# A change to a kernel

A Trainium2 kernel in Tile for eight cores. Each change is traced through the code before it is run; then its result is given, and at the end why.

## The inputs

From the reference program:

~~~python
D_MODEL = 1024
BATCH = 1
SEQ = 512
DEPTH = 2
EPS = 1e-6
D_FF = 2816
RET_HEADS = 4
RET_DK = 128
RET_DV = 256
RET_QK = RET_HEADS * RET_DK
RET_V = RET_HEADS * RET_DV
RET_CHUNK = 128
ROPE_BASE = 10000.0
DIL_CONFIGS = ((128, 1), (512, 4), (2048, 16))
DIL_HEADS_PER_GROUP = 4
DIL_HEADS = DIL_HEADS_PER_GROUP * len(DIL_CONFIGS)
DIL_DH = 128
DIL_WIDTH = DIL_HEADS * DIL_DH
DIL_OUT = DIL_HEADS_PER_GROUP * DIL_DH
N_BUCKETS = 32
MAX_DISTANCE = 1024
NEG = -1e30
IN_SIZES = (RET_QK, RET_QK, RET_V, RET_V, DIL_WIDTH, DIL_WIDTH, DIL_WIDTH, D_MODEL, D_MODEL)
IN_WIDTH = sum(IN_SIZES)
IN_SPLITS = tuple(int(s) for s in np.cumsum(IN_SIZES)[:-1])
kernel_name = "hybrid_retention_dilated_macaron_encoder"
_drawn_inputs = setup_float32
def setup_float32(seed: int = 0) -> dict:
    key = jax.random.key(0)
    ks = jax.random.split(key, 24)
    f32 = jnp.float32
    nrm = lambda k, shape, fan_in: jax.random.normal(k, shape, f32) * (fan_in ** -0.5)
    gain = lambda k, shape: 1.0 + 0.02 * jax.random.normal(k, shape, f32)
    decay_exp = (5.0 + jnp.arange(RET_HEADS, dtype=f32))[None, None, :] + \
        0.25 * jax.random.uniform(ks[9], (DEPTH, 2, RET_HEADS), f32)
    return {
        "x": jax.random.normal(ks[0], (BATCH, SEQ, D_MODEL), f32),
        "rel_bias": 0.2 * jax.random.normal(ks[1], (N_BUCKETS, DIL_HEADS), f32),
        "norm_ffn1": gain(ks[2], (DEPTH, D_MODEL)),
        "ffn1_gate": nrm(ks[3], (DEPTH, D_MODEL, D_FF), D_MODEL),
        "ffn1_up": nrm(ks[4], (DEPTH, D_MODEL, D_FF), D_MODEL),
        "ffn1_down": nrm(ks[5], (DEPTH, D_FF, D_MODEL), D_FF),
        "norm_mix": gain(ks[6], (DEPTH, D_MODEL)),
        "w_in": nrm(ks[7], (DEPTH, D_MODEL, IN_WIDTH), D_MODEL),
        "b_gate": 0.02 * jax.random.normal(ks[8], (DEPTH, 2 * D_MODEL), f32),
        "ret_decay_exp": decay_exp,
        "ret_norm": gain(ks[10], (DEPTH, RET_V)),
        "w_ret_o": nrm(ks[11], (DEPTH, RET_V, D_MODEL), RET_V),
        "dil_q_norm": gain(ks[12], (DEPTH, DIL_DH)),
        "dil_k_norm": gain(ks[13], (DEPTH, DIL_DH)),
        "w_dil_o": nrm(ks[14], (DEPTH, DIL_OUT, D_MODEL), DIL_OUT),
        "w_out": nrm(ks[15], (DEPTH, D_MODEL, D_MODEL), D_MODEL),
        "norm_ffn2": gain(ks[16], (DEPTH, D_MODEL)),
        "ffn2_gate": nrm(ks[17], (DEPTH, D_MODEL, D_FF), D_MODEL),
        "ffn2_up": nrm(ks[18], (DEPTH, D_MODEL, D_FF), D_MODEL),
        "ffn2_down": nrm(ks[19], (DEPTH, D_FF, D_MODEL), D_FF),
    }
def setup_float32(seed=0):
    import zlib
    import numpy as np
    out = dict(_drawn_inputs(seed))
    spreads = {}
    factors = {'rel_bias': 3.463,
     'norm_ffn1': 3.932,
     'norm_mix': 2.862,
     'b_gate': 8.0,
     'ret_norm': 6.281,
     'dil_q_norm': 8.0,
     'dil_k_norm': 8.0,
     'norm_ffn2': 5.128}
    for name, (base, spread) in spreads.items():
        noise = np.random.default_rng([zlib.crc32(name.encode()), seed]).standard_normal(out[name].shape)
        drawn = base * np.exp(spread * noise) if base else spread * noise
        out[name] = __import__('jax').numpy.asarray(drawn.astype(out[name].dtype))
    for name, factor in factors.items():
        out[name] = (out[name] * factor).astype(out[name].dtype)
    return out
def setup_inputs():
    return {k: jnp.asarray(v).astype(jnp.bfloat16) for k, v in setup_float32(0).items()}
~~~

## The kernel

This version passes the check below. Parts that the changes do not touch are left out, as marked.

~~~python
import math
import numpy as np
import ml_dtypes
import concourse.bass as bass
from concourse.replica_groups import get_hbm_peer
from concourse import mybir
BF = mybir.dt.bfloat16
HF = mybir.dt.float16
F32 = mybir.dt.float32
AF = mybir.ActivationFunctionType
OP = mybir.AluOpType
AX = mybir.AxisListType
PSUM = bass.MemoryType.PSUM
# ... lines 14 to 17 left out
L = 2
FT = [(0, 128), (128, 128), (256, 96)]
CV, CK, CC, CA, CB, CD, CGA, CGB = 0, 320, 448, 576, 704, 832, 960, 1088
# ... lines 21 to 34 left out
def _t5_bucket(rel):
    nb, max_exact = 16, 8
    ret = np.where(rel > 0, nb, 0)
# ... lines 38 to 42 left out
def _consts():
# ... lines 44 to 46 left out
    hot = np.zeros((2, 35, 7 * 255), np.float32)
# ... lines 48 to 60 left out
    rot = np.zeros((128, 128), np.float32)
# ... lines 62 to 70 left out
    eye = np.eye(128, dtype=np.float32)
    return dict(hot=hot.astype(bf), cs=cs, rot=rot.astype(np.float16), delta=delta.reshape(2, 128, 1024).astype(np.float16), eye32=eye, eyeh=eye.astype(np.float16), eye=eye.astype(bf), flip=eye[::-1].astype(bf))
def kernel(tc, ins, outs):
    nc = tc.nc
    V, S, T, G, SP = nc.vector, nc.scalar, nc.tensor, nc.gpsimd, nc.sync
    E = mybir.EngineType
    S.preload_act_table_set("natural_log_exp_and_others")
    C = {k: nc.inline_tensor(v, name="c_" + k) for k, v in _consts().items()}
# ... lines 79 to 81 left out
    sh = nc.s_assert_within(SP.snap(spid >> 1), 0, 3, skip_runtime_bounds_check_because="rank is below 8")
    gpid = G.snap(G.partition_id())
    gh = nc.s_assert_within(G.snap(gpid >> 1), 0, 3, skip_runtime_bounds_check_because="rank is below 8")
    gj = G.snap(gpid & 1, min_val=0, max_val=1)
    vj = V.snap(V.partition_id() & 1, min_val=0, max_val=1)
    from contextlib import ExitStack
    with ExitStack() as es:
        def pool(name, bufs=1, space=None):
            kw = {} if space is None else {"space": space}
            return es.enter_context(tc.tile_pool(name=name, bufs=bufs, **kw))
        cp = pool("const")
        wp = pool("w")
        ap1 = pool("act1")
# ... lines 95 to 103 stand in the diff
        g1r = ap1.tile([128, 1024], BF, name="g1r", tag="ZD")
        S.dma_start(out=g1r[:], in_=ins["norm_ffn1"][0].partition_broadcast(128))
        xt = []
        xr = ins["x"][0].rearrange("(i r) d -> r i d", r=4)
        for r in range(4):
# ... lines 109 to 132 stand in the diff
        V.memset(gnb[:], 0.0)
        def ld(key, src, n):
            c = ld.c
            for l in range(L):
                GC[key, l] = c + l * (n // L)
            G.dma_start(out=gnb[:, c:c + n], in_=src)
            ld.c += n
        ld.c = 0
        for nm in ("norm_mix", "norm_ffn2", "norm_ffn1"):
# ... lines 142 to 159 stand in the diff
        for qb in range(2):
            G.dma_start(out=cso[:, :, 128 * qb:128 * qb + 128], in_=C["cs"][:, :, bass.ds(gj * 128 + 256 * qb, 128)])
        def gcol(nm, l, d=0):
            c = GC[nm, l] + d
            return gn[:, c:c + 1]
        queue = []
        def wload(out, in_):
            one = SP.dma_start(out=out, in_=in_)
            if len(queue) >= AHEAD:
                tc.add_manual_dep(one.ins, queue[-AHEAD].name, mybir.DependencyInfo(mybir.DependencyClass.Sync, mybir.DependencyReason.DATA), reason="few weight loads in flight")
            queue.append(one.ins)
        def load_ffn(l, w):
            wg = wp.tile([128, 8, 352], BF, name=f"wg{w}_{l}", tag=f"wg{w}")
            wu = wp.tile([128, 8, 352], BF, name=f"wu{w}_{l}", tag=f"wu{w}")
            wd = wp.tile([128, 8, 3, 128], BF, name=f"wd{w}_{l}", tag=f"wd{w}")
            gs = ins[f"ffn{w}_gate"][l].rearrange("(k p) f -> p k f", p=128)
            us = ins[f"ffn{w}_up"][l].rearrange("(k p) f -> p k f", p=128)
# ... lines 177 to 180 left out
            ds = ins[f"ffn{w}_down"][l]
            ds = ds.rearrange("(r f) d -> f r d", r=8)
            for m, (o, n) in enumerate(FT):
                wload(wd[0:n, :, m, :], ds[o:o + n, :, :])
            return wg, wu, wd
        def load_mix(l):
            wm = wp.tile([128, 8, WMC], BF, name=f"wm_{l}", tag="wm")
            ws = ins["w_in"][l].rearrange("(k p) c -> p k c", p=128)
            def ld(dst, n, src):
# ... lines 190 to 222 left out
        STT = []
        for hf in range(2):
# ... lines 225 to 231 left out
        XN = ap2.tile([128, 2, 8, 256], HF, name="XN0", tag="XN")
        fb = ap1.tile([3, 1785], BF, name="fb", tag="OAR")
        gp = dr.tile([3, 1785], BF, name="gp")
        def bias_rows():
            for i in range(4):
                w = min(510, 1785 - 510 * i)
                pb = mm(f"pb{i}")
                T.matmul(pb[0:3, 0:w], lhsT=rbl[:], rhs=hot[:, 510 * i:510 * i + w], start=True, stop=True)
                V.tensor_copy(fb[:, 510 * i:510 * i + w], pb[0:3, 0:w])
# ... lines 241 to 269 left out
        bt0 = cp.tile([128, 2, 512], BF, name="bt0")
# ... lines 271 to 286 left out
        def setup_bias_tiles():
            SP.dma_start(out=gp[:], in_=fb[:])
            gpa = gp[:]
            for qb in range(2):
                SP.dma_start(out=bt0[:, qb, :].rearrange("p (a b) -> p a b", a=4),
                            in_=bass.AP(gpa.tensor, gpa.offset + (2 - 2 * qb) * 255, [[1, 128], [255, 4], [1, 128]]))
            for g in range(2):
                SP.dma_start(out=bt12[:, 128 * g:128 * g + 128],
                            in_=bass.AP(gpa.tensor, gpa.offset + (1 + g) * 1785 + 6 * 255, [[1, 128], [1, 128]]))
        def setup_decay(l, c):
            t1 = ap1.tile([128, 512], F32, name="dt1", tag="eg")
            t2 = ap1.tile([128, 512], F32, name="dt2", tag="tm")
            dc = dl[:, 512 * c:512 * c + 512]
            V.tensor_scalar(t1[:], dc, 0.0, lg[:, 2 * l:2 * l + 1], OP.max, OP.mult)
            V.tensor_scalar(t2[:], dc, 0.0, lgn[:, 2 * l + 1:2 * l + 2], OP.min, OP.mult)
            V.tensor_tensor(t1[:], t1[:], t2[:], OP.add)
            S.activation(DT[l][:, 2 * c:2 * c + 2, :], t1[:].rearrange("p (a b) -> p a b", a=2), AF.Exp, bias=kst[:])
# ... lines 304 to 307 left out
        class Exchange:
# ... lines 309 to 311 left out
            def send(self, out, in_, pat="R p f -> S p R f", acquire=None):
                sem = self.cc.sems[self.i]
                self.i += 1
                inc = self.cc.remote_dma_broadcast_einops(out, in_, remote_sem=sem, repeat=pat)
                self.cc.wait_inc(sem, inc, acquire=[out if acquire is None else acquire])
            def pair(self, sends, acquire):
# ... lines 318 to 322 left out
                    for there, here in sends(arm.logical % 2):
                        self.cc.remote_dma(there, here, remote_sem=sem, pid=peer.peer_pid, routing_id=peer.peer_routing_id, dma_engine_mask=peer.peer_dma_mask)
                self.cc.wait_inc(sem, 16 * n, acquire=acquire)
        def sigmoid(dst, src, nbias=None):
            if nbias is None:
                S.activation(dst, src, AF.Exp, scale=-1.0)
            else:
                S.activation(dst, src, AF.Exp, bias=nbias, scale=-1.0)
            S.activation(dst, dst, AF.Ln, bias=onet[0:dst.shape[0], :])
# ... lines 332 to 344 stand in the diff
            return H
        def newXN():
            return ap2.tile([128, 2, 8, 256], HF, name=f"XN{uid()}", tag="XN")
        class Scale:
            def __init__(self):
                self.L = ap2.tile([128, 512], F32, name="L")
                self.R = ap2.tile([128, 512], F32, name="R")
                self.q = ap2.tile([128, 512], F32, name="q")
        def scale0():
            sc0 = Scale()
            lp = mm("lp")
            for r in range(4):
                dg = ap3.tile([128, 128], F32, name="dg", tag="e")
                V.tensor_scalar(dg[:], eye32[:], lc0[:, r:r + 1], None, OP.mult)
                T.matmul(lp[:, 128 * r:128 * r + 128], lhsT=of32[:], rhs=dg[:], start=True, stop=True)
            V.tensor_copy(sc0.L[:], lp[:])
            S.activation(sc0.R[:], sc0.L[:], AF.Exp, scale=-0.5)
            return sc0
        class Norm:
            def __init__(self, ex, gain, XNn, prev):
                self.ex, self.gain, self.XNn, self.prev = ex, gain, XNn, prev
                self.new = Scale()
                self.sq = {}
            def send(self, hf):
                c = slice(256 * hf, 256 * hf + 256)
                pl = ap1.tile([128, 256], HF, name=f"pl{uid()}", tag=f"pl{hf}")
                V.scalar_tensor_tensor(pl[:], xres[:, c], self.gain, self.prev.R[:, c], OP.mult, OP.mult)
                self.ex.send(self.XNn[:, hf], pl[:])
            def square(self, hf):
                sq = self.sq[hf] = ap2.tile([128, 256], BF, name="nsq")
                S.activation(sq[:], xres[:, 256 * hf:256 * hf + 256], AF.Square)
            def stats(self, hf):
                st = mm("st")
                T.matmul(st[:, 0:256], lhsT=o1[:], rhs=self.sq[hf][:], start=True, stop=True)
                row = ap2.tile([1, 256], F32, name="row")
                V.tensor_copy(row[:], st[0:1, 0:256])
                self.ex.send(STT[hf][0:8, :], row[:], "R p f -> S (R p) f", acquire=STT[hf][:])
            def apply(self, hf):
                c = slice(256 * hf, 256 * hf + 256)
                rp = mm("rp")
                T.matmul(rp[:, 0:256], lhsT=of32[:], rhs=STT[hf][:], start=True, stop=True)
                S.activation(self.new.L[:, c], rp[:, 0:256], AF.Ln, bias=epst[:], scale=1.0 / 1024)
# ... lines 387 to 393 stand in the diff
                for k in range(8):
                    T.matmul(gu[0:n, 0:256], lhsT=wg[:, k, o:o + n], rhs=XN[:, hf, k, :], start=k == 0, stop=k == 7)
            def up(gu, m, hf):
                o, n = FT[m]
                for k in range(8):
                    T.matmul(gu[0:n, 256:512], lhsT=wu[:, k, o:o + n], rhs=XN[:, hf, k, :], start=k == 0, stop=k == 7)
            with ExitStack() as st:
                if before:
                    gu00 = mm("gu")
                    gate(gu00, 0, 0)
                    before.apply(0)
                    up(gu00, 0, 0)
                    before.stats(1)
                HA = [[ap1.tile([128, 8, 256], HF, name=f"HA{uid()}", tag=f"HA{hf}{m}") for m in range(3)] for hf in range(2)]
                shared = [HA[hf][m][:] for hf in range(2) for m in range(3)]
                if FA is None:
                    ex = Exchange(st, shared + [STT[0][:], STT[1][:], XNn[:, 0], XNn[:, 1]], 10)
# ... lines 411 to 416 stand in the diff
                        for k in range(8):
                            for m, (o, n) in enumerate(FT):
                                T.matmul(gus[m][0:n, 0:256], lhsT=wg[:, k, o:o + n], rhs=XN[:, hf, k, :], start=k == 0, stop=k == 7, skip_group_check=True)
                                T.matmul(gus[m][0:n, 256:512], lhsT=wu[:, k, o:o + n], rhs=XN[:, hf, k, :], start=False, stop=k == 7, skip_group_check=True)
                    for m, (o, n) in enumerate(FT):
                        if first and hf == 0:
                            gu = gus[m]
                        elif (hf, m) == (0, 0):
                            gu = gu00
                        else:
                            gu = mm("gu")
                            gate(gu, m, hf)
# ... lines 429 to 449 stand in the diff
                            T.matmul(dps[hf][:, 0:256], lhsT=wd[0:n, r, m, :], rhs=HA[hf][m][0:n, r, :], start=m == 0 and r == 0, stop=m == 2 and r == 7)
# ... lines 451 to 456 stand in the diff
                    nx.send(0)
                    nx.square(0)
                    down(1, (0,))
                    nx.stats(0)
                    down(1, (1, 2))
                    resid(1)
# ... lines 463 to 470 stand in the diff
                    resid(0)
                    down(1, (0, 1))
                    final(ex, FA, 0)
                    down(1, (2,))
                    resid(1)
                    final(ex, FA, 1)
        ovw = outs[0][0].rearrange("(i r) d -> r i d", r=4)
        def final(ex, FA, hf):
            pf = mm("pf")
            for b in range(2):
                T.transpose(pf[:, 128 * b:128 * b + 128], xres[:, 256 * hf + 128 * b:256 * hf + 128 * b + 128], eye32[:])
            fo = ap1.tile([128, 2, 128], BF, name=f"fo{hf}")
            V.tensor_copy(fo[:].rearrange("p a b -> p (a b)"), pf[:, 0:256])
            ex.send(FA[hf][:], fo[:], "R p b f -> S p b R f")
            for b in range(2):
                SP.dma_start(out=ovw[2 * hf + b], in_=FA[hf][:, b, :, :].rearrange("p r f -> p (r f)"))
        def mix(l, XN, w, gain, XNn, before):
            wm, wro, wdo, wo = w
            with ExitStack() as st:
                q = before.new.q
                pa, pb, pk, pc = [mm(n) for n in ("pa", "pb", "pk", "pc")]
                def proj(ps, col, X):
                    for k in range(8):
                        T.matmul(ps, lhsT=wm[:, k, col:col + 128], rhs=X[:, k, :], start=k == 0, stop=k == 7, skip_group_check=True)
                qc = ap1.tile([128, 4], F32, name="qc")
                def vrv(b):
# ... lines 497 to 502 stand in the diff
                    for b in range(2):
                        T.matmul(qp[:, b:b + 1], lhsT=q[:, 256 * hf + 128 * b:256 * hf + 128 * b + 128], rhs=m32[:], start=True, stop=True)
                    V.tensor_copy(qc[:, 2 * hf:2 * hf + 2], qp[:, 0:2])
                def put(dst, src, eng):
                    if eng is S:
                        S.activation(dst, src, AF.Copy)
                    else:
                        V.tensor_copy(dst, src)
# ... lines 511 to 516 left out
                proj(pa[:, 0:256], CA, XN[:, 0])
                before.apply(0)
                proj(pb[:, 0:256], CB, XN[:, 0])
                before.stats(1)
                OAR = [ap1.tile([128, 8, 2, 128], HF, name=f"OAR{qb}", tag=["OAR", "HA10"][qb]) for qb in range(2)]
                OAD = [ap1.tile([128, 8, 128], HF, name=f"OAD{qb}", tag=["OAD", "HA01"][qb]) for qb in range(2)]
                MA = [ap1.tile([128, 8, 256], HF, name=f"MA{jj}", tag=["HA11", "HA12"][jj]) for jj in range(2)]
                ZK = ap1.tile([128, 2, 512], HF, name="ZK")
                ZC = ap1.tile([128, 2, 2, 256], HF, name="ZC")
                ZAB = ap1.tile([128, 2, 2, 2, 256], HF, name="ZAB")
                ZD = ap1.tile([128, 2, 2, 256], HF, name="ZD")
                VE = ap1.tile([128, 2, 4, 320], HF, name="VE", tag="XO")
                ex = Exchange(st, [a[:] for a in OAR + OAD + MA + [ZK, ZC, ZAB, ZD, VE]] + [STT[0][:], STT[1][:], XNn[:, 0], XNn[:, 1]], 14)
# ... lines 530 to 544 stand in the diff
                V.tensor_tensor(ZK[:, bass.ds(vj, 1), :].squeeze(1), pk[:], q[:], OP.mult)
                proj(pc[:, 256:512], CC, XN[:, 1])
                put(places(ZC[:, bass.ds(aj, 1)].squeeze(1)), blocks(pc[:]), S)
                ex.pair(lambda j: [(ZK[:, j, :], ZK[:, j, :]), (ZC[:, j, 1 - j, :], ZC[:, j, 1 - j, :])], [ZK[:], ZC[:]])
                RK = ap1.tile([128, 512], HF, name="RK")
                K0 = ap1.tile([128, 512], HF, name="K0")
                RQ = ap1.tile([128, 256], HF, name="RQ")
                OQK = ap1.tile([128, 5, 256], HF, name="OQK")
                QK = ap1.tile([128, 5, 256], HF, name="QK")
# ... lines 554 to 557 left out
                t4 = ap1.tile([128, 256], HF, name="rt4")
                sq1 = ap1.tile([128, 1280], BF, name="sq1")
                sq0 = ap1.tile([128, 512], BF, name="sq0")
                rr0 = ap1.tile([128, 768], F32, name="rr0", tag="eg")
                rr1 = ap1.tile([128, 1024], F32, name="rr1", tag="HA00")
                oqk = OQK[:].rearrange("p a b -> p (a b)")
                qk = QK[:].rearrange("p a b -> p (a b)")
                def mine(dst, src, n=()):
                    f = qo[:]
# ... lines 567 to 577 stand in the diff
                    T.matmul(msx[:], lhsT=o128[:], rhs=sq1[:, 256 + 512 * x:768 + 512 * x], start=True, stop=True)
                    S.activation(rr1[:, 512 * x:512 * x + 512], msx[:], AF.Ln, bias=epst[:])
                S.activation(rr1[:], rr1[:], AF.Exp, scale=-0.5)
                mine(RQ0[:], ZC[:, 0, bass.ds(vj, 1), :].squeeze(1))
                mine(OQK[:, 0, :], ZC[:, 1, bass.ds(vj, 1), :].squeeze(1))
                jq = mm("jq")
                T.matmul(jq[:], lhsT=roth[:], rhs=ZK[:, 0, :], start=True, stop=True)
                jq2 = mm("jq2")
                T.matmul(jq2[:, 0:256], lhsT=roth[:], rhs=RQ0[:], start=True, stop=True)
                V.tensor_tensor(sq0[:], ZK[:, 1, :], ZK[:, 1, :], OP.mult)
                V.tensor_tensor(sq1[:, 0:256], oqk[:, 0:256], oqk[:, 0:256], OP.mult)
                V.tensor_tensor(t1[:], ZK[:, 0, :], cs[:, 0, :], OP.mult)
                V.tensor_tensor(t3[:], RQ0[:], cso[:, 0, :], OP.mult)
                V.tensor_tensor(t2[:], jq[:], cs[:, 1, :], OP.mult)
                V.tensor_tensor(t4[:], jq2[:, 0:256], cso[:, 1, :], OP.mult)
                V.tensor_tensor(RK[:], t1[:], t2[:], OP.add)
                V.tensor_tensor(RQ[:], t3[:], t4[:], OP.add)
                pd = mm("pd")
                proj(pd[:, 0:256], CD, XN[:, 0])
                ms0 = mm("ms0")
                T.matmul(ms0[:], lhsT=o128[:], rhs=sq0[:], start=True, stop=True)
                ms1 = mm("ms1")
                T.matmul(ms1[:, 0:256], lhsT=o128[:], rhs=sq1[:, 0:256], start=True, stop=True)
                S.activation(rr0[:, 0:512], ms0[:], AF.Ln, bias=epst[:])
                S.activation(rr0[:, 512:768], ms1[:, 0:256], AF.Ln, bias=epst[:])
                S.activation(rr0[:], rr0[:], AF.Exp, scale=-0.5)
                proj(pd[:, 256:512], CD, XN[:, 1])
                put(places(ZD[:, bass.ds(aj, 1)].squeeze(1)), blocks(pd[:]), S)
                ex.pair(lambda j: [(ZD[:, j, 1 - j, :], ZD[:, j, 1 - j, :])], [ZD[:]])
                PT = ap1.tile([128, 4, 256], BF, name="PT")
                for i in range(2):
                    sp = mm("sp")
                    for kk in range(2):
                        kb = 2 * i + kk
                        T.matmul(sp[:, 256 * kk:256 * kk + 256], lhsT=RK[:, 128 * kb:128 * kb + 128], rhs=RQ[:], start=True, stop=True)
                    V.tensor_tensor(PT[:, 2 * i:2 * i + 2, :], sp[:].rearrange("p (a b) -> p a b", a=2), DT[l][:, 2 * i:2 * i + 2, :], OP.mult)
                V.scalar_tensor_tensor(qk[:, 256:768], oqk[:, 256:768], gcol("dil_q_norm", l), rr1[:, 0:512], OP.mult, OP.mult)
                V.scalar_tensor_tensor(qk[:, 768:1280], oqk[:, 768:1280], gcol("dil_k_norm", l), rr1[:, 512:1024], OP.mult, OP.mult)
                V.scalar_tensor_tensor(K0[:], ZK[:, 1, :], gcol("dil_k_norm", l), rr0[:, 0:512], OP.mult, OP.mult)
                V.scalar_tensor_tensor(qk[:, 0:256], oqk[:, 0:256], gcol("dil_q_norm", l), rr0[:, 512:768], OP.mult, OP.mult)
                EG = ap1.tile([128, 2, 2, 256], F32, name="EG", tag="HA02")
                def gates(hf, pg):
                    proj(pg[:, 0:256], CGA, XN[:, hf])
                    proj(pg[:, 256:512], CGB, XN[:, hf])
                def gmul(hf, pg):
                    z = ap2.tile([128, 512], F32, name="z")
                    V.tensor_tensor(z[:].rearrange("p (a b) -> p a b", a=2), pg[:].rearrange("p (a b) -> p a b", a=2), both(q[:, 256 * hf:256 * hf + 256]), OP.mult)
                    return z
                def gsig(hf, z):
                    e = EG[:, hf].rearrange("p a b -> p (a b)")
                    for d in range(2):
# ... lines 629 to 636 stand in the diff
                        T.matmul(ro[:, 256 * d:256 * d + 256], lhsT=VE[:, d, kb, 0:128], rhs=PT[:, kb, :], start=kb == 0, stop=kb == 3)
                rsq = ap1.tile([128, 512], BF, name="rsq")
                S.activation(rsq[:], ro[:], AF.Square)
                RG = ap1.tile([128, 2, 256], HF, name="RG")
# ... lines 641 to 650 stand in the diff
                    T.matmul(s12[:, b:b + 256], lhsT=flip[:], rhs=bt12[:], start=True, stop=False, skip_group_check=True)
                    for g in range(2):
# ... lines 653 to 666 stand in the diff
                prs, dgs = [], []
                def soft(qb):
                    pr = ap2.tile([128, 768], HF, name="pr")
                    den = ap2.tile([128, 2], F32, name="den")
                    S.activation(pr[:, 0:512], s0[qb][:], AF.Exp, bias=nms[qb][:], accum_out=den[:, 0:1])
                    S.activation(pr[:, 512:768], s12[:, 256 * qb:256 * qb + 256], AF.Exp, bias=nms[qb][:], accum_out=den[:, 1:2])
                    prs.append(pr)
                    dgs.append(den)
                def soft2(qb):
                    den = dgs[qb]
                    V.tensor_tensor(den[:, 0:1], den[:, 0:1], den[:, 1:2], OP.add)
                    V.reciprocal(den[:, 0:1], den[:, 0:1])
                    dg = ap2.tile([128, 128], HF, name="dgh")
                    V.tensor_scalar(dg[:], eyeh[:], den[:, 0:1], None, OP.mult)
                    dgs[qb] = dg
                def pv_(qb):
                    pts = ap2.tile([128, 6, 128], HF, name="pts")
                    for c in range(2):
                        ptp = mm("ptp")
                        for i in range(3):
                            T.matmul(ptp[:, 128 * i:128 * i + 128], lhsT=prs[qb][:, 384 * c + 128 * i:384 * c + 128 * i + 128], rhs=dgs[qb][:], start=True, stop=True)
                        put(pts[:, 3 * c:3 * c + 3, :].rearrange("p a b -> p (a b)"), ptp[:, 0:384], S if c == 0 else V)
                    return pts
                def ov_(qb, pts):
                    ov = mm("ov")
                    for i in range(6):
                        lv = V0[:, i, :] if i < 4 else V12[:, i - 4, qb, :]
                        T.matmul(ov[:, 0:128], lhsT=lv, rhs=pts[:, i, :], start=i == 0, stop=i == 5)
                    V.tensor_copy(OBD[:, 128 * qb:128 * qb + 128], ov[:, 0:128])
# ... lines 696 to 733 stand in the diff
                    V.tensor_tensor(tm[:], EG[:, jj], py[jj][:].rearrange("p (a b) -> p a b", a=2), OP.mult)
# ... lines 735 to 740 stand in the diff
                        T.matmul(pw[jj][:, 0:256], lhsT=wo[:, k, :], rhs=MA[jj][:, k, :], start=k == 0, stop=k == 7)
                    xs = xres[:, 256 * jj:256 * jj + 256]
                    V.tensor_tensor(xs, xs, pw[jj][:, 0:256], OP.add)
                out(0)
                nx.send(0)
                nx.square(0)
                out(1)
                nx.stats(0)
                nx.send(1)
                nx.square(1)
                return nx
        nx = None
        for l in range(L):
            XM = newXN()
            nx = ffn(XN, wf1, gcol("norm_mix", l), XM, nx, first=l == 0)
            if l == 0:
                wf2 = load_ffn(0, 2)
            if l + 1 < L:
                wf1 = load_ffn(l + 1, 1)
            X2 = newXN()
            nx = mix(l, XM, wmix, gcol("norm_ffn2", l), X2, nx)
# ... lines 762 to 768 stand in the diff
                ffn(X2, wf2, None, None, nx, FA=FA)
~~~

## The check

Each version is built for the chip and then run in the instruction-level simulator with its race detector on. The run must end, and the outputs must be finite and agree with the reference within bounds. A version can fail by a data race, a semaphore race, a deadlock, NaN or inf, wrong values, a read of memory that it has not written, or a refusal by the build. The simulator fills memory that was never written with NaN and refuses most reads of bytes that still belong to an earlier tile. Tile gives a tile its slot at its first write; tiles of one tag take their slots in the order in which the code first writes them, while other ready work may be reordered; a deadlock over slots is found when the kernel is built. The race detector takes semaphore waits and drains, with what follows from them, as order. Queue order serves between TensorE's matmuls and transposes, except in the row-tile case below; on another engine it does not order a compute instruction's write after an earlier compute instruction's read, whatever the distance. It also counts as data races, when nothing orders them, two engines on one PSUM bank and 32-partition quadrant, reads included; two matmuls from different row tiles of one tiling mode into one bank and quadrant; and two Pool instructions in which different Q7 cores both read or both write the same 16 partitions, the cores being counted from each operand's start partition. A wait on an engine's compute instruction covers its earlier compute instructions. Most reads of SBUF or PSUM bytes last written under another tensor's name are refused, padding included.

## Change 1, to the kernel above

~~~diff
--- before.py
+++ after.py
@@ -95,9 +95,12 @@
         ap2 = pool("act2", 2)
         ap3 = pool("act3", 3)
         dr = pool("dram", 1, DRAM)
-        pm = pool("pm", 8, PSUM)
+        pm = pool("pm", 6, PSUM)
+        pd_ = pool("pd", 2, PSUM)
         def mm(name, shape=(128, 512)):
             return pm.tile(list(shape), F32, name=name, tag="mm")
+        def mm2(name):
+            return pd_.tile([128, 512], F32, name=name, tag="m2")
         es.enter_context(tc.manual_schedule(engines={E.PE, E.Activation, E.DVE, E.SP}))
         eyeh = cp.tile([128, 128], HF, name="eyeh")
         S.dma_start(out=eyeh[:], in_=C["eyeh"][:, :])
@@ -109,24 +112,16 @@
             a = ap1.tile([128, 1024], BF, name=f"xt{r}", tag=["tm", "OQK", "PT", "ZK"][r])
             SP.dma_start(out=a[:], in_=xr[r])
             xt.append(a)
-        rbl = cp.tile([35, 3], BF, name="rbl")
-        G.dma_start(out=rbl[:], in_=C["eye"][93:128, 125:128])
-        hot = ap1.tile([35, 1785], BF, name="hot", tag="XO")
-        G.dma_start(out=hot[:], in_=C["hot"][bass.ds(gj, 1), :, :].squeeze(0))
-        G.dma_start(out=rbl[0:32, :], in_=ins["rel_bias"].rearrange("b (g h) -> b g h", h=4)[:, :, bass.ds(gh, 1)].squeeze(2))
-        de = cp.tile([128, 4], BF, name="de")
-        for l in range(L):
-            for d in range(2):
-                G.dma_start(out=de[:, 2 * l + d:2 * l + d + 1], in_=ins["ret_decay_exp"][l, d, bass.ds(gh, 1)].partition_broadcast(128))
+        eye32 = cp.tile([128, 128], F32, name="eye32")
+        S.dma_start(out=eye32[:], in_=C["eye32"][:, :])
         eye = cp.tile([128, 128], BF, name="eye")
-        G.dma_start(out=eye[:], in_=C["eye"][:, :])
+        S.dma_start(out=eye[:], in_=C["eye"][:, :])
         flip = cp.tile([128, 128], BF, name="flip")
-        G.dma_start(out=flip[:], in_=C["flip"][:, :])
-        eye32 = cp.tile([128, 128], F32, name="eye32")
-        G.dma_start(out=eye32[:], in_=C["eye32"][:, :])
+        S.dma_start(out=flip[:], in_=C["flip"][:, :])
+        roth = cp.tile([128, 128], HF, name="rot")
+        S.dma_start(out=roth[:], in_=C["rot"][:, :])
         xc = ap1.tile([128, 4, 128], BF, name="xc", tag="ZC")
-        for r in range(4):
-            G.dma_start(out=xc[:, r, :], in_=xr[r][:, bass.ds(gpid * 128, 128)])
+        G.dma_start(out=xc[:], in_=ins["x"][0].rearrange("(i r) d -> i r d", r=4)[:, :, bass.ds(gpid * 128, 128)])
         gn = cp.tile([128, 32], F32, name="gn")
         gnb = cp.tile([128, 32], BF, name="gnb")
         GC = {}
@@ -142,18 +137,21 @@
             ld(nm, ins[nm][:, bass.ds(gpid * 128, 128)].rearrange("l p -> p l"), 2)
         for nm in ("dil_q_norm", "dil_k_norm"):
             ld(nm, ins[nm].rearrange("l p -> p l"), 2)
-        for l in range(L):
-            GC["ret", l] = ld.c
-            G.dma_start(out=gnb[:, ld.c:ld.c + 2], in_=ins["ret_norm"].rearrange("l (h d p) -> l h p d", h=4, d=2)[l, bass.ds(gh, 1)].squeeze(0))
-            ld.c += 2
-        for l in range(L):
-            GC["b", l] = ld.c
-            G.dma_start(out=gnb[:, ld.c:ld.c + 2], in_=ins["b_gate"].rearrange("l (d c p) -> l c p d", d=2, c=8)[l, bass.ds(gpid, 1)].squeeze(0))
-            ld.c += 2
+        for key, src in (("ret", ins["ret_norm"].rearrange("l (h d p) -> h p l d", h=4, d=2)[bass.ds(gh, 1)].squeeze(0)),
+                         ("b", ins["b_gate"].rearrange("l (d c p) -> c p l d", d=2, c=8)[bass.ds(gpid, 1)].squeeze(0))):
+            for l in range(L):
+                GC[key, l] = ld.c + 2 * l
+            G.dma_start(out=gnb[:, ld.c:ld.c + 4].rearrange("p (l d) -> p l d", l=2), in_=src)
+            ld.c += 4
+        de = cp.tile([128, 4], BF, name="de")
+        G.dma_start(out=de[:].rearrange("p (l d) -> p l d", l=2), in_=ins["ret_decay_exp"][:, :, bass.ds(gh, 1)].squeeze(2).partition_broadcast(128))
         dl = ap1.tile([128, 1024], HF, name="dl", tag="OAD")
         G.dma_start(out=dl[:], in_=C["delta"][bass.ds(gj, 1), :, :].squeeze(0))
-        roth = cp.tile([128, 128], HF, name="rot")
-        G.dma_start(out=roth[:], in_=C["rot"][:, :])
+        rbl = cp.tile([35, 3], BF, name="rbl")
+        G.dma_start(out=rbl[:], in_=C["eye"][93:128, 125:128])
+        hot = ap1.tile([35, 1785], BF, name="hot", tag="XO")
+        G.dma_start(out=hot[:], in_=C["hot"][bass.ds(gj, 1), :, :].squeeze(0))
+        G.dma_start(out=rbl[0:32, :], in_=ins["rel_bias"].rearrange("b (g h) -> b g h", h=4)[:, :, bass.ds(gh, 1)].squeeze(2))
         cs = cp.tile([128, 2, 512], HF, name="cs")
         G.dma_start(out=cs[:], in_=C["cs"][:, :, :])
         cso = cp.tile([128, 2, 256], HF, name="cso")
@@ -332,13 +330,15 @@
             S.activation(dst, dst, AF.Exp, scale=-1.0)
         def both(q):
             return q.unsqueeze(1).to_broadcast([q.shape[0], 2, 256])
-        def hidden(gu, n, hf, m, scale):
+        def hidden(gu, n, hf, scale):
             if scale is not None:
                 z = ap2.tile([128, 512], F32, name="z")
                 V.tensor_tensor(z[0:n, :].rearrange("p (a b) -> p a b", a=2), gu[0:n, :].rearrange("p (a b) -> p a b", a=2), both(scale.q[0:n, 256 * hf:256 * hf + 256]), OP.mult)
                 gu = z
             e = ap3.tile([128, 256], F32, name="e")
             sigmoid(e[0:n, :], gu[0:n, 0:256])
+            return gu, e
+        def hidden2(gu, e, n, hf, m):
             V.tensor_tensor(e[0:n, :], e[0:n, :], gu[0:n, 0:256], OP.mult)
             H = ap1.tile([128, 256], HF, name=f"H{uid()}", tag=f"H{hf}{m}")
             V.scalar_tensor_tensor(H[0:n, :], e[0:n, :], 1.0 / 64, gu[0:n, 256:512], OP.mult, OP.mult)
@@ -387,7 +387,7 @@
                 V.tensor_tensor(self.new.q[:, c], self.new.L[:, c], self.prev.L[:, c], OP.subtract)
                 S.activation(self.new.q[:, c], self.new.q[:, c], AF.Exp, scale=-0.5)
                 S.activation(self.new.R[:, c], self.new.L[:, c], AF.Exp, scale=-0.5)
-        def ffn(XN, w, gain, XNn, before, first=False, FA=None):
+        def ffn(XN, w, gain, XNn, before, first=False, FA=None, late=None):
             wg, wu, wd = w
             def gate(gu, m, hf):
                 o, n = FT[m]
@@ -411,6 +411,11 @@
                     nx = Norm(ex, gain, XNn, before.new if before else None)
                 else:
                     ex = Exchange(st, shared + [f[:] for f in FA], 8)
+                todo = []
+                def finish():
+                    hf, m, n, (gu, e) = todo.pop(0)
+                    H = hidden2(gu, e, n, hf, m)
+                    ex.send(HA[hf][m][0:n], H[0:n, :], acquire=HA[hf][m][:])
                 for hf in range(2):
                     if first and hf == 0:
                         gus = [mm("gu") for _ in range(3)]
@@ -429,21 +434,21 @@
                             up(gu, m, hf)
                             if (hf, m) == (0, 2):
                                 before.apply(1)
-                        H = hidden(gu, n, hf, m, before.new if before else None)
-                        ex.send(HA[hf][m][0:n], H[0:n, :], acquire=HA[hf][m][:])
+                        todo.append((hf, m, n, hidden(gu, n, hf, before.new if before else None)))
+                        if len(todo) > 1:
+                            finish()
                         if first and hf == 1:
                             if m == 0:
                                 setup_xres()
                                 setup_small()
                                 nx.prev = scale0()
-                                bias_rows()
-                                setup_bias_tiles()
                             else:
                                 setup_decay(0, m - 1)
+                finish()
                 dps = [None, None]
                 def down(hf, ms):
                     if dps[hf] is None:
-                        dps[hf] = mm("dps")
+                        dps[hf] = mm2("dps")
                     for m in ms:
                         o, n = FT[m]
                         for r in range(8):
@@ -451,6 +456,8 @@
                 def resid(hf):
                     xs = xres[:, 256 * hf:256 * hf + 256]
                     V.scalar_tensor_tensor(xs, dps[hf][:, 0:256], 32.0, xs, OP.mult, OP.add)
+                if late is not None:
+                    late()
                 if FA is None:
                     down(0, (0, 1, 2))
                     resid(0)
@@ -463,8 +470,8 @@
                     nx.send(1)
                     nx.square(1)
                     if first:
-                        setup_decay(1, 0)
-                        setup_decay(1, 1)
+                        bias_rows()
+                        setup_bias_tiles()
                     return nx
                 else:
                     down(0, (0, 1, 2))
@@ -497,6 +504,8 @@
                     pv = mm("pv")
                     for k in range(8):
                         T.matmul(pv[:, 0:320], lhsT=XN[:, b // 2, k, (b % 2) * 128:(b % 2) * 128 + 128], rhs=wm[:, k, CV:CV + 320], start=k == 0, stop=k == 7)
+                    return b, pv
+                def vout(b, pv):
                     S.activation(VE[:, bass.ds(aj, 1), b, :].squeeze(1), pv[:, 0:320], AF.Copy, scale=qc[:, b:b + 1])
                 def qcols(hf):
                     qp = mm("qp")
@@ -530,15 +539,16 @@
                 nx = Norm(ex, gain, XNn, before.new)
                 proj(pk[:, 0:256], CK, XN[:, 0])
                 proj(pc[:, 0:256], CC, XN[:, 0])
+                v0 = vrv(0)
                 qcols(0)
-                vrv(0)
-                before.apply(1)
-                vrv(1)
+                vout(*v0)
+                vout(*vrv(1))
                 proj(pa[:, 256:512], CA, XN[:, 1])
                 put(places(ZAB[:, bass.ds(aj, 1), :, 0].squeeze(1)), blocks(pa[:]), S)
                 proj(pb[:, 256:512], CB, XN[:, 1])
                 put(places(ZAB[:, bass.ds(vj, 1), :, 1].squeeze(1)), blocks(pb[:]), V)
                 ex.pair(lambda j: [(ab_peer(j), ab_peer(j))], [ZAB[:]])
+                before.apply(1)
                 qo = ap1.tile([128, 256], HF, name="qo")
                 V.tensor_copy(qo[:].rearrange("p (h i) -> p h i", h=2), q[:].rearrange("p (h b i) -> p h b i", h=2, b=2)[:, :, bass.ds(vj, 1), :].squeeze(2))
                 proj(pk[:, 256:512], CK, XN[:, 1])
@@ -567,11 +577,12 @@
                     for _ in n:
                         f = f.unsqueeze(1)
                     V.tensor_tensor(dst, src, f.to_broadcast([128, *n, 256]) if n else f, OP.mult)
+                v2 = vrv(2)
                 qcols(1)
-                vrv(2)
+                vout(*v2)
                 mine(OQK[:, 1:5, :].rearrange("p (x g) q -> p g x q", x=2), ZAB[:, :, bass.ds(vj, 1)].squeeze(2), (2, 2))
                 V.tensor_tensor(sq1[:, 256:1280], oqk[:, 256:1280], oqk[:, 256:1280], OP.mult)
-                vrv(3)
+                vout(*vrv(3))
                 ex.pair(lambda j: [(VE[:, j].rearrange("p a b -> p (a b)"), VE[:, j].rearrange("p a b -> p (a b)"))], [VE[:]])
                 for x in range(2):
                     msx = mm("msx")
@@ -629,8 +640,6 @@
                         S.activation(EG[:, hf, d, :], z[:, 256 * d:256 * d + 256], AF.Exp, bias=gcol("b", l, d), scale=-1.0)
                     S.activation(e, e, AF.Ln, bias=onet[:])
                     S.activation(e, e, AF.Exp, scale=-1.0)
-                pg = [mm("pg"), None]
-                gates(0, pg[0])
                 ro = mm("ro")
                 for d in range(2):
                     for kb in range(4):
@@ -641,10 +650,18 @@
                 rg = RG[:].rearrange("p a b -> p (a b)")
                 mine(RG[:], ZD[:, :, bass.ds(vj, 1), :].squeeze(2), (2,))
                 s12 = mm("s12")
-                s0 = [mm("s0"), mm("s0")]
+                s0 = [mm("s0"), None]
                 OBD = ap1.tile([128, 256], HF, name="OBD")
                 V12 = ap1.tile([128, 2, 2, 128], HF, name="V12")
                 V0 = ap1.tile([128, 4, 128], HF, name="V0")
+                nms = [None, None]
+                def score0(qb):
+                    qs = slice(128 * qb, 128 * qb + 128)
+                    T.matmul(s0[qb][:], lhsT=flip[:], rhs=bt0[:, qb, :], start=True, stop=False, skip_group_check=True)
+                    T.matmul(s0[qb][:], lhsT=QK[:, 0, qs], rhs=K0[:], start=False, stop=True, skip_group_check=True)
+                    nms[qb] = ap2.tile([128, 1], F32, name="nm")
+                    V.tensor_reduce(nms[qb][:], s0[qb][:], AX.X, OP.max, negate=True)
+                    V.tensor_tensor(nms[qb][:], nms[qb][:], nmp[:, qb:qb + 1], OP.min)
                 for qb in range(2):
                     qs = slice(128 * qb, 128 * qb + 128)
                     b = 256 * qb
@@ -653,14 +670,7 @@
                         T.matmul(s12[:, b + 128 * g:b + 128 * g + 128], lhsT=QK[:, 1 + g, qs], rhs=QK[:, 3 + g, qs], start=False, stop=True, skip_group_check=True)
                 nmp = ap2.tile([128, 2], F32, name="nmp")
                 V.tensor_reduce(nmp[:], s12[:].rearrange("p (a b) -> p a b", a=2), AX.X, OP.max, negate=True)
-                nms = [None, None]
-                for qb in range(2):
-                    qs = slice(128 * qb, 128 * qb + 128)
-                    T.matmul(s0[qb][:], lhsT=flip[:], rhs=bt0[:, qb, :], start=True, stop=False, skip_group_check=True)
-                    T.matmul(s0[qb][:], lhsT=QK[:, 0, qs], rhs=K0[:], start=False, stop=True, skip_group_check=True)
-                    nms[qb] = ap2.tile([128, 1], F32, name="nm")
-                    V.tensor_reduce(nms[qb][:], s0[qb][:], AX.X, OP.max, negate=True)
-                    V.tensor_tensor(nms[qb][:], nms[qb][:], nmp[:, qb:qb + 1], OP.min)
+                score0(0)
                 ms = mm("ms")
                 for d in range(2):
                     T.matmul(ms[:, 0:256], lhsT=o256[:], rhs=rsq[:, 256 * d:256 * d + 256], start=d == 0, stop=d == 1)
@@ -696,38 +706,37 @@
                     ex.send(OAD[qb][:], OBD[:, 128 * qb:128 * qb + 128])
                 eg = ap1.tile([128, 512], F32, name="eg")
                 sigmoid(eg[:], rg)
+                soft(0)
                 rr = ap1.tile([128, 256], F32, name="rr")
                 S.activation(rr[:], ms[:, 0:256], AF.Ln, bias=epst[:])
                 S.activation(rr[:], rr[:], AF.Exp, scale=-0.5)
-                soft(0)
                 V.tensor_copy(V0[:].rearrange("p b (j d) -> p j b d", j=2), VE[:, :, :, 128:192])
                 V.tensor_copy(V12[:], VE[:, :, :, 192:320].rearrange("p g (h b) d -> p g h b d", h=2)[:, :, :, bass.ds(vj, 1), :].squeeze(3))
                 for d in range(2):
                     V.scalar_tensor_tensor(eg[:, 256 * d:256 * d + 256], eg[:, 256 * d:256 * d + 256], gcol("ret", l, d), rg[:, 256 * d:256 * d + 256], OP.mult, OP.mult)
                 soft2(0)
-                soft(1)
-                V.tensor_tensor(eg[:].rearrange("p (a b) -> p a b", a=2), eg[:].rearrange("p (a b) -> p a b", a=2), both(rr[:]), OP.mult)
+                pg = [mm("pg"), None]
+                gates(0, pg[0])
                 OBR = ap1.tile([128, 2, 2, 128], HF, name="OBR")
-                for qb in range(2):
+                def ret(qb):
                     V.tensor_tensor(OBR[:, qb], ro[:].rearrange("p (d b i) -> p d b i", d=2, b=2)[:, :, qb, :], eg[:].rearrange("p (d b i) -> p d b i", d=2, b=2)[:, :, qb, :], OP.mult)
                     ex.send(OAR[qb][:].rearrange("p a b c -> p a (b c)"), OBR[:, qb].rearrange("p b c -> p (b c)"))
-                    if qb == 0:
-                        soft2(1)
-                pg[1] = mm("pg")
-                proj(pg[1][:, 0:256], CGA, XN[:, 1])
+                V.tensor_tensor(eg[:].rearrange("p (a b) -> p a b", a=2), eg[:].rearrange("p (a b) -> p a b", a=2), both(rr[:]), OP.mult)
+                ret(0)
                 pts0 = pv_(0)
-                proj(pg[1][:, 256:512], CGB, XN[:, 1])
+                s0[1] = mm("s0")
+                score0(1)
                 ov_(0, pts0)
-                pts1 = pv_(1)
-                z = [gmul(0, pg[0]), gmul(1, pg[1])]
-                gsig(0, z[0])
-                ov_(1, pts1)
-                gsig(1, z[1])
-                py = [mm("py"), mm("py")]
-                for jj in range(2):
+                soft(1)
+                z0 = gmul(0, pg[0])
+                gsig(0, z0)
+                ret(1)
+                soft2(1)
+                py = [mm2("py"), mm2("py")]
+                def py_ret(jj):
                     for k in range(8):
                         T.matmul(py[jj][:, 0:256], lhsT=wro[:, k, :], rhs=OAR[jj][:, 2 * (k // 2):2 * (k // 2) + 2, k % 2, :], start=k == 0, stop=k == 7, skip_group_check=True)
-                for jj in range(2):
+                def py_dil(jj):
                     for k in range(4):
                         T.matmul(py[jj][:, 256:512], lhsT=wdo[:, k, :], rhs=OAD[jj][:, 2 * k:2 * k + 2, :], start=k == 0, stop=k == 3, skip_group_check=True)
                     tm = ap1.tile([128, 2, 256], F32, name="tm")
@@ -735,6 +744,16 @@
                     mg = ap1.tile([128, 256], HF, name=f"mg{jj}")
                     V.tensor_tensor(mg[:], tm[:, 0, :], tm[:, 1, :], OP.add)
                     ex.send(MA[jj][:], mg[:])
+                py_ret(0)
+                pts1 = pv_(1)
+                py_dil(0)
+                ov_(1, pts1)
+                pg[1] = mm("pg")
+                gates(1, pg[1])
+                z1 = gmul(1, pg[1])
+                gsig(1, z1)
+                py_ret(1)
+                py_dil(1)
                 pw = [mm("pw"), mm("pw")]
                 def out(jj):
                     for k in range(8):
@@ -762,7 +781,7 @@
             if l + 1 < L:
                 wmix = load_mix(l + 1)
                 XN = newXN()
-                nx = ffn(X2, wf2, gcol("norm_ffn1", l + 1), XN, nx)
+                nx = ffn(X2, wf2, gcol("norm_ffn1", l + 1), XN, nx, late=lambda: [setup_decay(1, c) for c in range(2)])
                 wf2 = load_ffn(l + 1, 2)
             else:
                 FA = [ap1.tile([128, 2, 8, 128], BF, name=f"FA{hf}", tag=["OAR", "OAD"][hf]) for hf in range(2)]
~~~

### Trace

1. Hunks in order.
- Pools: `pm` goes from 8 to 6 banks; new `pd_` has 2 banks, tag `m2`, reached through `mm2`.
- Setup DMAs: `rbl`, `hot`, `de`, `eye`, `flip`, `eye32`, `roth` change queue or place; `xc`, `gnb` and `de` loads are merged.
- `hidden` is split into `hidden` and `hidden2`; ffn gains `late`, `todo` and `finish`.
- `bias_rows` and `setup_bias_tiles` move to the end of the first ffn; `setup_decay(1, ·)` leaves that place.
- `dps` and `py` take `mm2`.
- mix: `vrv` is split with `vout`; `before.apply(1)` moves later; `gates`, `score0`, `ret`, `py_ret`, `py_dil` are reordered.
- Driver: the second ffn of layer 0 gets `late=lambda: [setup_decay(1, c) for c in range(2)]`.

2. PSUM budget. 6 + 2 tiles of [128,512] F32 are 2 KiB each, one bank each: 8 banks, exactly the 8 per partition in the Trainium skill's PSUM page. It fits.

3. Merged DMAs. `xc` is [128,4,128] and its source is `i r d` sliced to [128,4,128]: equal. For `gnb`, `ld.c` is 10 after five `ld` calls; "ret" takes columns 10..13 with `GC[key, l] = ld.c + 2 * l`, so l=1 starts at 12, and the view `(l d)` puts (l,d) at 10+2l+d. "b" takes 14..17, within 32. The source for "ret" is `h p l d` cut at h, giving [128,2,2]; "b" is `c p l d`, the same. `de` column 2l+d matches the old loop. `rbl` keeps its order: the 35-row write, then rows 0..31 from `rel_bias`. All names are written before use.

4. Does the delayed `hidden2` keep tiles too long? Trip (0,0): `todo` holds one entry, nothing finishes. Trip (0,1): `finish` pops (0,0). Trip (1,0): pops (0,2). After the loop, `finish()` pops (1,2). There are six sends, as before, in the same order, so the counts 10 and 8 stand. With a scale, `z` has 2 buffers: `z` of trip i+1 needs the one of trip i-1, last read in a `finish` that DVE issues earlier. That closes.

5. The first ffn, trip (1,0): e(1,0) stays pending while `scale0` writes four `dg` tiles under tag "e" in `ap3` (3 buffers). One slot is held, two remain, and each `dg` is released by its matmul. Slots come from a free pool, so `dg` 2 can take the slot of `dg` 0. The gu of (1,0) also holds one of 6 banks; `lp` needs one more. The body of `setup_xres` is left out, so its bank count cannot be formed here.

6. mix, banks at the start. Tiles `pa`, `rp`, `pb`, `st`, `pk`, `pc` fill 6. `pv` of `vrv(0)` takes the slot of `rp`, freed by the Ln on ScalarE; `qp` takes that of `st`, freed by the copy into `row`. Both readers are earlier on their engines. `vrv(1)` then uses the slot of `qp` or of the first `pv`, whose readers are `V.tensor_copy(qc...)` and `vout(*v0)`, both earlier. No cycle.

7. mix, banks in the middle. Live at `gates(0, pg[0])`: `ro`, `s12`, `pg0`, since `soft(0)` frees `s0[0]` and the rr Ln frees `ms`. `pv_(0)` adds two `ptp`, `s0[1]` makes six. `ov` takes a `ptp` slot freed by an earlier `put`. `soft(1)` then frees `s0[1]` and `s12`, `gmul(0)` frees `pg0`, `ret(1)` frees `ro`. The two `py` tiles follow the `dps` pair, which `resid` has read. No cycle among banks.

8. mix, names and data. `score0` reads `nmp`, assigned before `score0(0)`. `prs[1]` is appended by `soft(1)` before `pv_(1)`. `py_dil(0)` reads `EG[:, 0]`, written by `gsig(0, z0)`; `py_dil(1)` reads `EG[:, 1]`, written by `gsig(1, z1)`. `py_ret` and then `py_dil` in one bank: the second start clears bits but not data, by the Trainium skill's PSUM page, and the first group is already complete. Sends now go OAR0, OAD0, OAR1, MA0, OAD1, MA1; the total remains 14.

9. Moved `bias_rows`: it reads `hot` (tag "XO") and writes `fb` (tag "OAR"). The next users of those tags printed are `VE` and `OAR[0]` in mix(0), after the first ffn. The readers of `hot` and `fb` are therefore before those first writes. That closes.

10. Moved `setup_decay(1, c)`: which tile does it read, and is the tile still held? The line is `dc = dl[:, 512 * c:512 * c + 512]`, with `dl = ap1.tile([128, 1024], HF, name="dl", tag="OAD")`. `ap1 = pool("act1")` has `bufs=1`. Tag "OAD" has one slot of 2048 bytes per partition.

11. Who else takes that slot? `OAD = [ap1.tile([128, 8, 128], HF, name=f"OAD{qb}", tag=["OAD", "HA01"][qb]) ...]` in `mix`. At l=0 the driver runs the first ffn, then `mix(0, ...)`, then `ffn(X2, wf2, ..., late=...)`, where `late()` runs after the `finish()` that ends the H sends. In the old code the last readers of `dl` were in the first ffn, before mix(0) writes `OAD[0]`. Now `dl` has readers two stages later, on the far side of `OAD[0]`.

12. Follow the slot by hand.
- `dl` is filled by a Pool DMA at setup and read by `setup_decay(0, 0)` and `(0, 1)` in the first ffn. Its release depends on all its accessors, so also on the two `V.tensor_scalar(... dc ...)` of each `setup_decay(1, c)`.
- In mix(0), `Exchange(st, [a[:] for a in OAR + OAD + ...])` and `ex.send(OAD[qb][:], OBD[...])` need `OAD[0]` in the same slot. It is free only after the release of `dl`.
- `py_dil(0)` on TensorE reads `OAD[jj]`, so it waits for that send; then DVE's `V.tensor_tensor(tm[:], EG[:, jj], py[jj]...)` waits for `py`.
- DVE is under `tc.manual_schedule(engines={E.PE, E.Activation, E.DVE, E.SP})`, so its `setup_decay(1, 0)` in `late()` stands after that tm instruction.
- Hence: release of `dl` ← DVE `setup_decay(1, ·)` ← DVE tm in mix(0) ← `py_dil(0)` ← `OAD[0]` ← release of `dl`. A closed ring.

13. Can something break the ring? Another slot would, but `act1` has one buffer. Reordering DVE would, but the manual schedule keeps DVE's code order, and `late` also follows mix's `xres` results through the ffn. A fresh copy of `dl` would, but the diff adds none and `setup_decay` is printed with `dl` itself. `dl` is therefore not read as stale bytes: its hold is never given up, so the wait comes first.

14. Weighing. Steps 2 to 9 close, apart from the unseen bank count in `setup_xres`. Step 12 is a cycle in slot order, independent of timing: `OAD[0]` waits for `dl`, whose last readers are queued behind users of `OAD[0]`. It would be met when the kernel is built, before any simulation, so no value, race or NaN can come earlier. The forecast is a deadlock over the "OAD" slot.

Verdict before the run: it deadlocks (chance of passing: 4 in 100).

### Result

The version deadlocked.

~~~text
concourse.bass_interp.DeadlockException: Deadlock detected!
Tile OAD0_666 (needed by I-675, InstRemoteDMABroadcastHostgenTriggerAnt from kernel.py::308) is waiting for a slot of tag 'OAD' of pool 'act1' (bufs=1); all of that tag's slots are held by dl_162.
Tile wm_1_3671 (needed by I-3672, InstDMACopy from kernel.py::165) is waiting for a slot of tag 'wm' of pool 'w' (bufs=1); all of that tag's slots are held by wm_0_188.
If the tiles on a line above must be live at the same time, raise bufs= for their tag or give some of them another tag.
Core 0, ins I-709, InstActivation from kernel.py::509 deadlocked waiting for instruction I-675, InstRemoteDMABroadcastHostgenTriggerAnt from kernel.py::308 to complete in instruction I-709
Core 0, ins I-719, InstActivation from kernel.py::509 deadlocked waiting for instruction I-709, InstActivation from kernel.py::509 to complete in instruction I-719
Core 0, ins I-719, InstActivation from kernel.py::509 deadlocked waiting for instruction I-675, InstRemoteDMABroadcastHostgenTriggerAnt from kernel.py::308 to complete in instruction I-719
Core 0, ins I-728, InstActivation from kernel.py::517 deadlocked waiting for instruction I-675, InstRemoteDMABroadcastHostgenTriggerAnt from kernel.py::308 to complete in instruction I-728
Core 0, ins I-728, InstActivation from kernel.py::517 deadlocked waiting for instruction I-719, InstActivation from kernel.py::509 to start in instruction I-728
Core 0, ins I-737, InstTensorCopy from kernel.py::519 deadlocked waiting for instruction I-675, InstRemoteDMABroadcastHostgenTriggerAnt from kernel.py::308 to complete in instruction I-737
Core 0, ins I-737, InstTensorCopy from kernel.py::519 deadlocked waiting for instruction I-728, InstActivation from kernel.py::517 to complete in instruction I-737
Core 0, ins I-738, BassTileSwitchBlock from kernel.py::319 deadlocked waiting for instruction I-737, InstTensorCopy from kernel.py::519 to complete in instruction I-738
[cut]
~~~

## Trying a fix

Step 12 found it: `OAD0_666` is the `OAD[0]` of `mix(0)`, needed by I-675 at line 308, and `dl_162` holds the one "OAD" slot of `act1` for `setup_decay(1, c)`. `wm_1_3671` waits behind it. A second load of `dl` after `mix(0)` ends the hold.

~~~diff
--- before.py
+++ after.py
@@ -782,4 +782,6 @@
                 wmix = load_mix(l + 1)
                 XN = newXN()
+                dl = ap1.tile([128, 1024], HF, name="dl1", tag="OAD")
+                G.dma_start(out=dl[:], in_=C["delta"][bass.ds(gj, 1), :, :].squeeze(0))
                 nx = ffn(X2, wf2, gcol("norm_ffn1", l + 1), XN, nx, late=lambda: [setup_decay(1, c) for c in range(2)])
                 wf2 = load_ffn(l + 1, 2)
~~~

The first `dl` is last read by `setup_decay(0, 1)`, so `OAD[0]` can follow. `dl1` waits for `py_dil(0)`, is read in `late()`, and is free before `mix(1)`. The tag keeps its 2048 bytes, and no announced count changes. The closure sees the rebound `dl`. The risks are one more Pool DMA using `gj` late in the kernel and a fault in the reordered mix or in the left-out `setup_xres` that the deadlock hid. These leave the odds favourable. Chance of passing: 80 in 100.

The patched version was refused by the build.

~~~text
ValueError: Unable to balance aps with more than 3 dims for APs gnb_151 and ret_norm with shapes [128, 4, 1, 1] and [128, 2, 2, 1]; aps [[32, 128], [1, 4], [1, 1], [1, 1]] and [[1, 128], [1024, 2], [128, 2], [1, 1]]
Generated at kernel.py:144
ant_traceback:   File "test.py", line 546, in test_kernel
_ret = kernel(tc, ins, outs)
File "kernel.py", line 144, in kernel
G.dma_start(out=gnb[:, ld.c:ld.c + 4].rearrange("p (l d) -> p l d", l=2), in_=src)
I-158:  PL DMACopy out=[sym_ap(gnb_151), R64[Pool_bcreg0_lo:Pool_bcreg0_hi]] in=[sym_ap(ret_norm), R64[Pool_bcreg0_lo:Pool_bcreg0_hi]] queue=qPoolDynamic mode=Copy oob_is_err=True cce_op=AluOpType.bypass single_packet=False ant_dge_precooked=False  update:S[DMASW6_88]+=16 layer=timed_kernel
~~~

### A second try, on top of the first

The first fault is gone: no slot wait is reported, and a refusal by the build that the deadlock hid now shows. It names `gnb_151` and `ret_norm`, generated at line 144, the merged load of change 1. After `h p l d` is cut at h, `ret_norm` has p step 1, l step 1024 and d step 128. Two steps of d make 256, not 1024, so l and d cannot fold; with the single element last, `[128, 2, 2, 1]` has four dimensions against the three allowed. In `b_gate` l steps 2048 and d 1024, and in `ret_decay_exp` 8 and 4, so these two fold into four elements; in `xc` i steps 4096 and r 1024, which fold too. The repair takes l out of the "ret" access. That shared line is where, so "b" is split with it, while `de` and `xc` stay merged.

~~~diff
--- before.py
+++ after.py
@@ -142,5 +142,5 @@
             for l in range(L):
                 GC[key, l] = ld.c + 2 * l
-            G.dma_start(out=gnb[:, ld.c:ld.c + 4].rearrange("p (l d) -> p l d", l=2), in_=src)
+                G.dma_start(out=gnb[:, ld.c + 2 * l:ld.c + 2 * l + 2], in_=src[:, l, :])
             ld.c += 4
         de = cp.tile([128, 4], BF, name="de")
~~~

Each "ret" load becomes 128 partitions, two elements of step 128 and the single element: three dimensions, the same access as before change 1. Columns 10 to 13 and 14 to 17 keep their places, and `GC` is unchanged. Two more Pool DMAs at setup bring no new buffer. What stays open is whether the merged `de` load folds as counted, and whether the reordered mix, not yet simulated, hides a race. Neither seems likely. Chance of passing: 80 in 100.

The patched version passed the check.

The run confirms both patches together; the patched version was not run on a chip. They cure both faults. They give up the merged `gnb` loads, four DMAs in place of two, and add a second load of `dl`; no run shows that "b" had to be split. A slot of its own for `dl` would be another place to mend. The first try's "The tag keeps its 2048 bytes" is false: `FA1` shares "OAD" and takes 4096.

## Why change 1 failed

Two rules decide it. A slot returns only after all of a tile's accessors. Before change 1, `dl` and `OAD[0]` shared their tag too, but `setup_decay(1, 0)` and `(1, 1)` ended the first ffn, before `OAD[0]` was written. The moved readers cannot go ahead of mix(0): `dt1` and `dt2` use tags "eg" and "tm", which mix(0) writes earlier in the code, and its `tm` needs `OAD[jj]` through `py`.

The second rule is from the build's refusal: a DMA access that still has more than three dimensions after folding, the single element counted, cannot be balanced. Dimensions with a count above one fold only where the outer step is the inner step times the inner count. Before change 1, each `ret_norm` load took one l, so there was nothing to fold.

On a chip. The build stops while the instructions are being ordered, so no program exists and nothing reaches a chip.

The trace in hindsight. Steps 10 to 12 decided the first fault. Step 10 is false in the size of the slot: `FA1`, [128, 2, 8, 128] in BF, also carries tag "OAD", and a slot is as large as the largest tile of its tag, so it has at least 4096 bytes per partition, not 2048. The cycle does not turn on the size.

Step 13's "`late` also follows mix's `xres` results through the ffn" is false as a data dependence and adds nothing to DVE's queue order: the printed lines of `setup_decay` read `dl`, `lg`, `lgn` and `kst`, not `xres`. It also rested on what `manual_schedule` does, which is not printed.

Step 12's link through `py_dil(0)` is sound, but the message shows the block earlier, at I-675, likely the opening of the `Exchange`, whose lines are partly left out.

Step 3 compared shapes and columns, which agree, but did not count the dimensions that the `ret_norm` source keeps after folding. Step 14's "Steps 2 to 9 close" is therefore false for step 3, where the second fault was missed. The bank doubt of step 5 rests on left-out lines; the patched version builds with the same 6 and 2 banks, so it closes there.

To carry over. When a reader of a setup tile is moved later, list every tile that shares its tag and pool and check, in code order, which are first written between the tile's old and new last reader: unless the moved reader can go ahead of those writes, with one buffer there may be none, and with more the other buffers must be enough for them. When DMAs are merged, compare the steps as well as the shapes, and count the dimensions that do not fold.
